# A change to a kernel

A Trainium2 kernel in Tile. Each change is traced through the code before it is run; then its result is given, and at the end why.

## The inputs

From the reference program:

~~~python
D_MODEL = 1024
BATCH = 1
SEQ = 512
DEPTH = 2
CHUNK = 128
N_MIXERS = 2
N_SGU_LAYERS = (DEPTH + 1) // 2
N_RET_LAYERS = DEPTH // 2
EPS = 1e-6
SGU_WIDTH = D_MODEL
SGU_GROUPS = 8
SGU_GROUP_DIM = SGU_WIDTH // SGU_GROUPS
RET_HEADS = 4
RET_QK_DIM = D_MODEL // RET_HEADS
RET_V_DIM = 2 * D_MODEL // RET_HEADS
RET_QK_WIDTH = RET_HEADS * RET_QK_DIM
RET_V_WIDTH = RET_HEADS * RET_V_DIM
RET_IN_WIDTH = 2 * RET_QK_WIDTH + 2 * RET_V_WIDTH
ROPE_BASE = 10000.0
FFN_HIDDEN = -(-8 * D_MODEL // (3 * 256)) * 256
kernel_name = "hybrid_sgu_retention_trunk"
_drawn_inputs = setup_inputs
def setup_inputs(seed: int = 0) -> dict:
    key = jax.random.key(seed)
    ks = jax.random.split(key, 16)
    f32 = jnp.float32
    def nrm(k, shape, scale):
        return jax.random.normal(k, shape, f32) * scale
    na, nb = N_SGU_LAYERS, N_RET_LAYERS
    x = jax.random.normal(ks[0], (BATCH, SEQ, D_MODEL), f32)
    positions = jnp.broadcast_to(jnp.arange(SEQ, dtype=jnp.int32), (BATCH, SEQ))
    return {
        "x": x,
        "positions": positions,
        "mix_norm_g": 1.0 + nrm(ks[1], (DEPTH, D_MODEL), 0.02),
        "ffn_norm_g": 1.0 + nrm(ks[2], (DEPTH, D_MODEL), 0.02),
        "final_norm_g": 1.0 + nrm(ks[3], (D_MODEL,), 0.02),
        "sgu_w_in": nrm(ks[4], (na, D_MODEL, 2 * SGU_WIDTH), D_MODEL ** -0.5),
        "sgu_w_s": nrm(ks[5], (na, SGU_GROUPS, CHUNK, CHUNK), CHUNK ** -0.5),
        "sgu_b_s": 1.0 + nrm(ks[6], (na, SGU_GROUPS, CHUNK), 0.02),
        "sgu_ln_g": 1.0 + nrm(ks[7], (na, SGU_WIDTH), 0.02),
        "sgu_ln_b": nrm(ks[8], (na, SGU_WIDTH), 0.02),
        "sgu_w_out": nrm(ks[9], (na, SGU_WIDTH, D_MODEL), SGU_WIDTH ** -0.5),
        "ret_w_in": nrm(ks[10], (nb, D_MODEL, RET_IN_WIDTH), D_MODEL ** -0.5),
        "ret_gn_g": 1.0 + nrm(ks[11], (nb, RET_V_WIDTH), 0.02),
        "ret_w_out": nrm(ks[12], (nb, RET_V_WIDTH, D_MODEL), RET_V_WIDTH ** -0.5),
        "ffn_w_gu": nrm(ks[13], (DEPTH, D_MODEL, 2 * FFN_HIDDEN), D_MODEL ** -0.5),
        "ffn_w_down": nrm(ks[14], (DEPTH, FFN_HIDDEN, D_MODEL), FFN_HIDDEN ** -0.5),
    }
def setup_inputs(seed=0):
    import zlib
    import numpy as np
    out = dict(_drawn_inputs(seed))
    spreads = {}
    factors = {'ffn_norm_g': 2.939,
     'final_norm_g': 3.003,
     'sgu_b_s': 3.881,
     'sgu_ln_g': 5.808,
     'sgu_ln_b': 6.458,
     'ret_gn_g': 7.015}
    for name, (base, spread) in spreads.items():
        noise = np.random.default_rng([zlib.crc32(name.encode()), seed]).standard_normal(out[name].shape)
        drawn = base * np.exp(spread * noise) if base else spread * noise
        out[name] = __import__('jax').numpy.asarray(drawn.astype(out[name].dtype))
    for name, factor in factors.items():
        out[name] = (out[name] * factor).astype(out[name].dtype)
    return out
~~~

## The kernel

This version passes the check below. Parts that the changes do not touch are left out, as marked.

~~~python
from contextlib import ExitStack
import concourse.bass as bass
import concourse.tile as tile
from concourse import mybir
from concourse.masks import make_identity
from concourse._compat import with_exitstack
F32 = mybir.dt.float32
F32R = mybir.dt.float32r
I32 = mybir.dt.int32
AF = mybir.ActivationFunctionType
ALU = mybir.AluOpType
PSUM = bass.MemoryType.PSUM
P = 128
T = 512
D = 1024
# ... lines 16 to 29 left out
N_GEN = 38
N_TMP = 5
# ... lines 32 to 34 left out
def inv2pi_parts():
    parts, rest, bit = [], INV2PI_EXACT, 14
    for _ in range(5):
        whole = rest >> (EXACT_BITS - bit)
        parts.append(float(whole) * 2.0 ** -bit)
        rest -= whole << (EXACT_BITS - bit)
        bit += 12
    return parts
EXACT_BITS = 96
INV2PI_EXACT = 0x28BE60DB9391054A7F09D5F4
from contextlib import nullcontext
class Job:
    def __init__(self, run, steps=(), work=True):
        self.run, self.steps, self.work = run, list(steps), work
class Chain:
    going = []
    def __init__(self, *steps):
        self.steps = list(steps)
        self.step()
        Chain.going.append(self)
    def step(self):
        if self.steps:
            self.steps.pop(0)()
    def finish(self):
        while self.steps:
            self.step()
    @staticmethod
    def all_step():
        going, Chain.going = Chain.going, []
        for c in going:
            c.step()
        Chain.going = [c for c in going + Chain.going if c.steps]
def pipeline(jobs):
    weighted = [j for j in jobs if j.steps]
    leads = sorted({n for j in weighted for n, _ in j.steps})
    at = dict.fromkeys(leads, 0)
    done = 0
    for job in jobs:
        for n in leads if done else leads[::-1]:
            while at[n] < min(len(weighted), done + n):
                for m, step in weighted[at[n]].steps:
                    if m == n:
                        step()
                at[n] += 1
        if job.steps:
            done += 1
# ... lines 81 to 97 stand in the diff
        return gen.tile(list(shape), dtype, tag="g", name=name)
    def XT(name, shape=(P, KD, T)):
        return xp.tile(list(shape), F32R, tag="x", name=name)
    def TMP(name):
        return tmp.tile([P, T], F32, tag="t", name=name)
    ps_free = [0, 1, 2, 3]
    ps_held = []
    def PS(name, shape=(P, 2, T)):
        s = ps_free.pop(0)
        t = psp.tile(list(shape), F32, tag=f"ps{s}", name=name)
        ps_held.append((t, s))
        return t
    def done(*tiles):
        for t in tiles:
            i = next(i for i, (u, _) in enumerate(ps_held) if u is t)
            ps_free.append(ps_held.pop(i)[1])
    def f32(t):
        return t.bitcast(F32)
    jobs = []
    def then(fn, work=False):
        jobs.append(Job(fn, work=work))
    late = []
    def late_one():
# ... lines 121 to 127 stand in the diff
    nc.gpsimd.memset(eps, EPS)
    onesr = const.tile([P, P], F32R, name="onesr")
    nc.vector.tensor_copy(onesr, ones)
    nc.scalar.activation(const.tile([P, 1], F32, name="first"), ones[:, 0:1], AF.Gelu_apprx_tanh)
    wake = PS("wake")
    for _ in range(WAKE):
        nc.tensor.matmul(wake[:, 0, 0:P], ones, ones, start=True, stop=True)
    done(wake)
    rows_in = {}
    def load_rows(queue, name, *srcs):
        n = sum(w.shape[0] * w.shape[1] for w in srcs) // P
        rows_in[name] = const.tile([n, P], F32, name=f"{name}_rows")
        r = 0
        for w in srcs:
            k = w.shape[0] * w.shape[1] // P
            queue.dma_start(rows_in[name][r:r + k], w.rearrange("l (m p) -> (l m) p", p=P))
            r += k
    def rows_to_cols(name):
        n = rows_in[name].shape[0]
        ps = PS(f"{name}_ps")
        nc.tensor.transpose(ps[:, 0, 0:n], rows_in[name], ident[0:n, 0:n])
        cols = const.tile([P, n], F32, name=f"{name}_cols")
        nc.vector.tensor_copy(cols, ps[:, 0, 0:n])
        done(ps)
        return lambda m: cols[:, m:m + 1]
    def fetch_tile(name, w, k0, nk, slices):
        wr = G(f"wr_{name}")
        c = 0
        for c0, n in slices:
            src = w[k0 * P:(k0 + nk) * P, c0:c0 + n].rearrange("(a p) n -> p a n", p=P)
            nc.sync.dma_start(wr[:, 0:nk, c:c + n], src)
            c += n
        return wr
    def halves(src, name, nk=2, cols=None, shape=(P, 2, T)):
        wh, wl = G(f"wh_{name}", F32R, shape), G(f"wl_{name}", F32R, shape)
        h, l, s = wh[:, 0:nk, :], wl[:, 0:nk, :], src[:, 0:nk, :]
        def high():
            if cols is None:
                nc.scalar.activation(h, s, AF.Copy)
            else:
                for a in range(nk):
                    nc.scalar.activation(h[:, a, :], s[:, a, :], AF.Copy, scale=cols[a])
        def low():
            if cols is None:
# ... lines 172 to 176 left out
    class Weights:
        def __init__(self, name, w, k0, slices, col_of=None):
            self.name, self.w, self.k0, self.slices = name, w, k0, slices
            self.cols = None if col_of is None else [col_of(k0 + a) for a in range(2)]
# ... lines 181 to 192 left out
    X = xpool.tile([P, NC, D], F32, name="X")
    def project_t(name, w, slices, evac, col_of=None, halves=(), mid=None):
        ws = [Weights(f"{name}_{kp}", w, 2 * kp, slices, col_of) for kp in range(KD // 2)]
        ps = []
        def run(kp, t0, t1):
            if not ps:
                ps.extend(PS(f"ps_{name}_{i}") for i in range(2))
            for m in range(4):
                o = ps[m // 2][:, m % 2, t0:t1]
                for a in range(2):
                    k = 2 * kp + a
                    sl = slice(m * P, (m + 1) * P)
                    first = k == 0 and (t1 == T)
                    three(o, ws[kp].h[:, a, sl], ws[kp].l[:, a, sl], xn["h"][:, k, t0:t1], xn["l"][:, k, t0:t1],
                          first, k == KD - 1)
        for kp in range(KD // 2):
            if halves:
                jobs.append(ws[kp].job(lambda kp=kp: run(kp, H, T)))
                if kp in halves:
                    then(late_one)
            else:
                jobs.append(ws[kp].job(lambda kp=kp: run(kp, 0, T)))
            if mid and kp in mid:
                then(mid[kp])
        rest = []
        if halves:
            for kp in range(KD // 2):
                rest.append(Job(lambda kp=kp: run(kp, 0, H)))
                if mid and ("h", kp) in mid:
                    rest.append(Job(mid["h", kp], work=False))
        rest.append(Job(lambda: (evac(ps), done(*ps)), work=False))
# ... lines 224 to 226 left out
    def project_n(name, w, slices, evac, col_of=None):
# ... lines 228 to 234 left out
        for kp in range(KD // 2):
            jobs.append(ws[kp].job(lambda kp=kp: run(kp)))
        then(lambda: (evac(ps), done(*ps)))
# ... lines 238 to 243 left out
    ORDER = ("P1", "P7", "P6", "Q4", "P5", "P2", "P3")
    LATER = ("P1", "P7", "P6", "P2", "P5", "Q4", "P3")
    FIRST = ("P1", "P2", "P7", "P6", "P5", "Q4", "P3")
    SPREAD = ("P1", "P7", "P6", "P2", "Q4", "P5", "P3")
# ... lines 248 to 250 left out
    def seven(name, w, groups, c1, c2, A, evac, mid=None, look=3, turned=False, order=ORDER, dma=(), onto=(),
              tied=(), early=0, apart=False, behind=1, wide=T):
        behind = {"P6": 1 if order is ORDER else 2, "Q4": 2} if wide < T else {"Q4": behind} if "P6" in onto else {}
# ... lines 254 to 256 left out
        asks = [(p, g) for p in order for g in range(len(groups))]
# ... lines 258 to 264 left out
        def load(p, b, g, s, nk):
            raw[p, b, g, s] = G(f"wr_{name}_{p}{b}_{g}_{s}", F32, (P, per, wide))
            nc.sync.dma_start(raw[p, b, g, s][:, 0:nk, :], source(b, g, s, nk))
        def add(p, b, g, s, nk):
            nc.gpsimd.dma_start(raw[p, 0, g, s][:, 0:nk, :], source(b, g, s, nk), accum_op=ALU.add)
        def fetch(p, g, s, nk):
            bs = BLOCKS[p]
            def first():
                load(p, bs[0], g, s, nk)
                raw[p, 0, g, s] = raw[p, bs[0], g, s]
            def second(b):
                return lambda: load(p, b, g, s, nk)
            if p in dma:
                n = len(bs) - 1
                return [(ADD + STEP * (n - 1) + LOAD, first)] + [
                    (ADD + STEP * (n - 1 - i), lambda b=b: add(p, b, g, s, nk)) for i, b in enumerate(bs[1:])]
            if p in FROM:
                return [(FETCH, second("21"))] if p == "Q4" and p not in onto else []
            if p == "P5":
                return [(FETCH, first)]
            return [(FETCH, first)] + [(FETCH, second(b)) for b in bs[1:]]
        def prepare(p, g, s, nk):
            lows = {}
            def plus(a, b):
                a, b = raw[a][:, 0:nk, :], raw[b][:, 0:nk, :]
                nc.vector.tensor_tensor(a, a, b, ALU.add)
            def total():
# ... lines 292 to 295 left out
                elif p == "P5":
                    plus((p, 0, g, s), ("P1", "11", g, s))
                elif p == "P6" and p not in onto:
                    plus((p, 0, g, s), ("P1", "11", g, s))
                elif p == "Q4" and p not in onto:
                    plus((p, 0, g, s), (p, "21", g, s))
            def high():
                parts[p, g, s], high_, lows[0] = halves(raw[p, 0, g, s], f"{name}_{p}_{g}_{s}", nk, shape=(P, per, wide))
                high_()
            def low():
                lows[0]()
                for q in onto:
                    if FROM[q] == p:
                        add(p, BLOCKS[q][-1], g, s, nk)
            return ([] if p in dma else [(SUM, total)]) + [(HIGH, high), (PREP, low)]
# ... lines 311 to 315 left out
        def matmuls(p, g, s, nk, c):
# ... lines 317 to 320 left out
            first = p in opens and (g, s) == steps[0][0:2]
            last = p in closes and (g, s, nk) == steps[-1]
            if not turned:
                for a in range(nk):
                    mm = three(o[:, c, :], ah[:, s + a, cs], al[:, s + a, cs], wh[:, a, :], wl[:, a, :],
                               first and a == 0, last and a == nk - 1)
                return mm
            for m in range(2 * c, min(2 * c + 2, wide // P)):
                ms = slice(m * P, (m + 1) * P)
                for a in range(nk):
                    three(o[:, m, :], wh[:, a, ms], wl[:, a, ms], ah[:, s + a, :], al[:, s + a, :],
                          first and a == 0 and m == 2 * c, last and a == nk - 1)
        def run(i):
            p, (g, s, nk) = order[i // len(steps)], steps[i % len(steps)]
            if apart and p == "P3" and i % len(steps) == 0:
                acc.update({("W", c): PS(f"W{c}_{name}") for c in range(2)})
            elif p in opens and i % len(steps) == 0:
                acc[chain[p]] = PS(f"{chain[p]}_{name}", (P, wide // P, H) if turned else (P, 2, T))
            if s == 0:
                j = asks.index((p, g))
                for q in asks[j:j + (1 if order is FIRST and p in FIRST[:2] or tied and i == 0 else look)]:
                    A(*q, ask=True)
            n = i % len(steps)
            if p != order[-1]:
                for c in range(2):
                    with tc.issue_after(xn["turned"].ins) if (p, n) in tied and c == 0 else nullcontext():
# ... lines 347 to 351 left out
            elif n < len(steps) - by_chunk:
                for c in range(2):
                    matmuls(p, g, s, nk, c)
            elif n == len(steps) - 1:
                for c in range(2):
                    with tc.issue_after(mm.ins) if apart and c == 1 else nullcontext():
# ... lines 358 to 366 left out
        return [Job(lambda i=i: run(i), [(n + early - behind.get(p, 0), step) for n, step in fetch(p, *st_)]
                    + [(n - behind.get(p, 0), step) for n, step in prepare(p, *st_)])
                for i, (p, st_) in enumerate((p, st_) for p in order for st_ in steps)]
    def rows(k0, n):
        return [(list(range(k0, k0 + n // 2)), list(range(k0 + n // 2, k0 + n)))]
    def combos(name, quarter, sizes):
        made = {}
        sums = {}
        def new(n, g, dtype=F32):
            return G(f"{name}_{n}_{g}", dtype, (P, 4, H))[:, 0:sizes[g], :]
        def summed(n, g, a, b, op, dst=None):
            sums[n, g] = new(n, g) if dst is None else sums[dst, g]
            nc.vector.tensor_tensor(sums[n, g], a, b, op)
        def A(p, g, ask=False):
            if (p, g) not in made:
                sign = -1.0 if p in ("P5", "P3") else 1.0
                h, l = new(f"{p}h", g, F32R), new(f"{p}l", g, F32R)
# ... lines 384 to 387 left out
                def total():
                    if p == "P7":
                        summed("S3", g, quarter(g, 0, 0), quarter(g, 1, 0), ALU.subtract)
                    elif p == "P6":
                        summed("S1", g, quarter(g, 1, 0), quarter(g, 1, 1), ALU.subtract)
                        summed("S2", g, sums["S1", g], quarter(g, 0, 0), ALU.subtract)
                    elif p == "P3":
                        summed("S4", g, sums["S2", g], quarter(g, 0, 1), ALU.add, "S2")
                def high():
                    nc.scalar.activation(h, src(), AF.Copy, scale=sign)
# ... lines 398 to 402 left out
                made[p, g] = Chain(*([total] if p in ("P7", "P6", "P3") else []), high, low), (h, l)
            chain, hl = made[p, g]
            if not ask:
                chain.finish()
            return hl
        return A
    def into_x(name, w, groups, A, ready=None, mid=None, look=3, halves=(0, 1), apart=False):
        norm = chunk_norm(name, ready, with_gain if apart else None) if ready else None
# ... lines 411 to 415 left out
        def dma_plus(q, i, j, ps, sign):
            t = G(f"{q}_{name}")
            nc.scalar.activation(t, ps, AF.Copy, scale=sign)
            nc.gpsimd.dma_start(X[:, 2 * i:2 * i + 2, j * T:(j + 1) * T], t, accum_op=ALU.add)
        def evac(p, acc, c):
            if p == "P1" and by_dma:
                dma_plus("s1", 0, 0, acc["X"], 1.0)
            elif p == "P1":
                t, q = G(f"s1_{name}"), X[:, 2 * halves[0]:2 * halves[0] + 2, 0:T]
                Chain(lambda: nc.scalar.activation(t, acc["X"], AF.Copy), lambda: nc.vector.tensor_tensor(q, q, t, ALU.add))
            elif p == "P7" and by_dma:
                dma_plus("s7", 1, 1, acc["Y"], -1.0)
            elif p == "P7":
                plus(1, 1, acc["Y"], ALU.subtract)
            elif p == "P6":
                plus(1, 0, acc["X"], ALU.add)
            elif p in ("Q4", "P5"):
                j, ps, op = (0, acc["Y"], ALU.add) if p == "Q4" else (1, acc["X"], ALU.subtract)
                last = norm and order.index(p) > order.index("P5" if p == "Q4" else "Q4")
# ... lines 435 to 441 left out
            elif p == "P2":
                plus(0, 0, acc["Z"], ALU.add)
# ... lines 444 to 446 left out
            elif norm:
                plus(0, 1, acc["W", c] if apart else acc["X"], ALU.subtract, (c,))
                norm(c, 1)
            elif c == 1:
                plus(0, 1, acc["X"], ALU.subtract)
        mid = dict(mid or {})
        n = sum((len(up) + 1) // 2 for up, low in groups)
        order = SPREAD if apart else ORDER if norm else LATER
        if norm and not apart:
            for at in (("P2", n - 2), ("P2", n - 1)):
                mid[at] = late_one
        if n > 2:
            made = seven(name, w, groups, 0, T, A, evac, mid, look, order=order, dma=("P7",), onto=("P6", "Q4"), apart=apart,
                  behind=1 if apart else 2)
        elif norm:
            made = seven(name, w, groups, 0, T, A, evac, mid, look, order=order, dma=("P7", "P5"), onto=("P6",), early=7)
        else:
            made = seven(name, w, groups, 0, T, A, evac, mid, look, order=order, dma=("P7", "P5"), onto=("Q4",))
        jobs.extend(made)
    def rsqrt_cols(src, n, scale, name):
        def new(q, bufs=2):
            return small.tile([P, n], F32, tag=f"{q}{n}", name=f"{q}_{name}", bufs=bufs)
        a = new("ra")
        nc.vector.tensor_scalar(a, src, scale, EPS, ALU.mult, ALU.add)
# ... lines 471 to 498 left out
    def chunk_norm(name, ready, half=None):
# ... lines 500 to 544 left out
    def normed(name, g, more=None):
        gt = []
        def ready(c, r):
            if not gt:
                gt.append(gain_tile(f"g_{name}", g))
            xs = G(f"xs_{name}_{c}", F32, (P, D))
            nc.vector.scalar_tensor_tensor(xs, X[:, c, :], r, gt[0], ALU.mult, ALU.mult)
            def turn_late():
                with tc.high_priority():
                    ps = turn(c, xs, name, more)
                done(ps)
            late.append(turn_late)
# ... lines 557 to 566 left out
    def xA(name):
# ... lines 568 to 571 left out
        def total(p):
# ... lines 573 to 618 left out
    def finish(c, r):
        for j in range(2):
            js = slice(j * T, (j + 1) * T)
            if (c, j) in gained:
                o = gained[c, j]
                if c == 1:
                    nc.vector.tensor_scalar(o, o, r, None, ALU.mult)
                else:
                    nc.scalar.activation(o, o, AF.Copy, scale=r)
            else:
                o = TMP(f"o{c}_{j}")
                nc.vector.scalar_tensor_tensor(o, X[:, c, js], r, fin[0][:, js], ALU.mult, ALU.mult)
            (nc.scalar if c == 0 else nc.sync).dma_start(out[c * P:(c + 1) * P, js], o)
# ... lines 632 to 680 left out
    def rotary_tables():
# ... lines 682 to 713 left out
        total = G("turns")[:, 0, :]
        nc.vector.scalar_tensor_tensor(total, al, parts[2], low, ALU.mult, ALU.add)
        yield
        for t, part in ((ah, parts[2]), (al, parts[1]), (ah, parts[1]), (al, parts[0]), (ah, parts[0])):
# ... lines 718 to 720 left out
            nc.vector.tensor_tensor(s, total, f, ALU.add)
            frac(s, total)
            yield
        quarter = TMP("quarter")
        nc.vector.tensor_scalar(quarter, total, 0.25, None, ALU.add)
        quarter = frac(quarter, TMP("quarter_turns"))
        nc.scalar.activation(CS[:, 1, :], total, AF.Sin, scale=TWOPI)
# ... lines 728 to 740 left out
    nc.sync.dma_start(add_b, sgu_b_s.rearrange("l g t -> l (g t)").to_broadcast([P, GROUPS * P]))
    R = G("R0")[:, 0, :]
    def prepare_mix():
        ps = PS("wsT", (P, GROUPS, P))
        for g in range(GROUPS):
            nc.tensor.transpose(ps[:, g, :], wsn[:, g, :], ident)
# ... lines 747 to 751 left out
    def prepare_bias():
# ... lines 753 to 755 left out
        for g in range(GROUPS):
            nc.vector.scalar_tensor_tensor(add_b[:, g, :], ps[:, g, :], lnb_col(g), add_b[:, g, :], ALU.mult, ALU.add)
        done(ps)
    def normalize_v():
        mv = small.tile([P, NC, 2], F32, tag="mv", name="mv", bufs=1)
# ... lines 761 to 779 left out
    def gate_u(j, ps):
# ... lines 781 to 790 left out
        if j == 1:
            nc.scalar.activation(small.tile([P, 1], F32, tag="root", name="root"), u[:, 0:1], AF.Square)
            nc.scalar.activation(small.tile([P, 1], F32, tag="root", name="root2"), eps, AF.Sqrt)
    def mix(j, half):
        for i in (2 * half, 2 * half + 1):
# ... lines 796 to 802 left out
            nc.vector.scalar_tensor_tensor(
                mx[g // 2][:, g % 2, :].rearrange("p (c t) -> p c t", t=P), ps[:, i % 2, :].rearrange("p (c t) -> p c t", t=P),
                lng_col(g), add_b[:, None, g, :].to_broadcast([P, NC, P]), ALU.mult, ALU.add)
# ... lines 806 to 813 left out
    def feed_forward(l, ready):
# ... lines 815 to 818 left out
        def hidden(u, i):
            gates[u].finish()
            return hq[u][i]
        def hidden_end(part, i):
            gates[4].finish()
            gates[5].finish()
            return he[part][i][:, 0:3, :]
        xparts = xA(f"f{l}")
        def unit(u, mid=None, order=LATER, tied=()):
            st_ = {}
            n = 2 if u == 5 else 4
            def copy(key, src):
                st_[key] = G(f"{key}_{l}_{u}", F32, (P, 4, H))[:, 0:n, :]
                nc.scalar.activation(st_[key], src, AF.Copy)
            def product(i, r, g, ms):
                if u < 4:
                    parts = [(hq[u][i][:, ms, :], ms)]
                elif u == 4:
# ... lines 837 to 841 left out
            def evac(p, acc, c):
# ... lines 843 to 846 left out
                elif p == "P1":
# ... lines 848 to 850 left out
                elif p == "P6":
                    copy("u2", acc["X"])
                elif p in ("Q4", "P2"):
                    a, ps = (st_["u2"], acc["Y"]) if p == "Q4" else (st_["s1"], acc["Z"])
                    gates[u] = Chain(lambda: nc.vector.tensor_tensor(a, a, ps, ALU.add),
                          lambda: nc.scalar.activation(a, a, AF.Silu),
                          *([lambda: product(0, st_["y7"], a, slice(0, n))] if p == "Q4" else []))
                elif p == "P5":
                    nc.vector.tensor_tensor(st_["y7"], st_["y7"], acc["X"], ALU.add)
                    if u == 5:
                        he.extend([[G(f"he{l}_{a}_{i}", F32, (P, 4, H)) for i in range(2)] for a in range(2)])
                elif p == "P3" and n == 4:
                    product(1, acc["X"], st_["s1"], slice(2 * c, 2 * c + 2))
                elif c == 1:
                    product(1, acc["X"], st_["s1"], slice(0, 2))
            first = order is FIRST
            c1, wide = (u * T, T) if u < 5 else (20 * P, 2 * P)
            return seven(f"gu{l}_{u}", w, rows(0, KD), c1, FF + c1, xparts, evac, mid, turned=True, order=order,
                         dma=("P7", "P5") if u == 0 else ("P7",), onto=("P6", "Q4") if u == 0 else ("Q4",) if u < 5 else (),
                         tied=tied, early=0 if u < 5 else 2, wide=wide)
        t = [list(range(4 * u, 4 * u + 4)) for u in range(5)]
        A = [combos(f"h{l}_0", lambda g, i, j: hidden(j, 1 - i), (4,)),
# ... lines 873 to 875 left out
        one = unit(0, order=FIRST)
        two = unit(1, {("P7", 1): lambda: A[0]("P1", 0, ask=True), ("P5", 0): lambda: A[0]("P7", 0, ask=True), ("P3", 1): lambda: A[0]("P6", 0, ask=True)},
                   order=FIRST, tied=(("P1", 0),))
        opened(one, two, xparts)
        jobs.extend(two[4:])
# ... lines 881 to 885 left out
        into_x(f"dn{l}_1", ffn_w_down[l], [(t[2], t[3]), ([16, 17, 20], [18, 19, 21])], A[1], ready, look=5, apart=ready is finish)
# ... lines 887 to 890 left out
    def rotate(ps, name, dst=None):
        cb = CS[:, 0:1, :].to_broadcast([P, 2, T])
        sb = CS[:, 1:2, :].to_broadcast([P, 2, T])
# ... lines 894 to 896 left out
        def rest():
            nc.vector.tensor_tensor(tc_[:, 0, :], tc_[:, 0, :], ts_[:, 1, :], ALU.subtract)
            nc.vector.tensor_tensor(tc_[:, 1, :], tc_[:, 1, :], ts_[:, 0, :], ALU.add)
        h, l = G(f"{name}h", F32R), G(f"{name}l", F32R)
        return (h, l), (rest, lambda: nc.scalar.activation(h, tc_, AF.Copy),
                        lambda: nc.vector.tensor_tensor(l, tc_, f32(h), ALU.subtract))
    OFF = (0, 512, 0, 896)
    def head(hd):
        st_ = {}
        ready = []
# ... lines 907 to 911 left out
        def project_qk(mid):
# ... lines 913 to 915 left out
            def copy(q, ts, src, sign=1.0):
                if q not in r:
                    r[q] = G(f"r{q}{hd}")
                nc.scalar.activation(r[q][:, :, ts], src, AF.Copy, scale=sign)
            def plus(q, ts, src, op):
                nc.vector.tensor_tensor(r[q][:, :, ts], r[q][:, :, ts], src, op)
            def evac(p, acc, c):
                if p == "P1":
                    copy("q", later, acc["X"])
                elif p == "P7":
                    copy("k", sooner, acc["Y"], -1.0)
                elif p == "P6":
                    copy("q", sooner, acc["X"])
                elif p == "Q4":
                    plus("q", sooner, acc["Y"], ALU.add)
                elif p == "P5":
                    plus("k", sooner, acc["X"], ALU.subtract)
                elif p == "P2":
                    plus("q", later, acc["Z"], ALU.add)
# ... lines 935 to 937 left out
                elif c == 1:
                    copy("k", later, acc["X"], -1.0)
                    st_["qk"].append(rotate(r["k"], f"k{hd}", r["k"]))
            jobs.extend(seven(f"qk{hd}", rw, rows(0, KD), hd * 2 * P, D + hd * 2 * P, xparts, evac, mid, turned=True, order=ORDER,
                              dma=("P7", "P5"), early=2, wide=2 * P))
# ... lines 943 to 945 left out
        def ready_to_score():
            st_["s"] = [(G(f"{n}{hd}", F32R, (P, W2)), const.tile([P, H], F32R, tag=n, name=f"{n}2_{hd}")) for n in ("sh", "sl")]
        def scores(i):
            dec = st_["qk"][0]
            for _, chain in st_["qk"][1:]:
                chain.finish()
# ... lines 952 to 962 left out
            ready.append(Chain(lambda: nc.vector.tensor_tensor(s[:, 0:n], o, dec[:, 0:n], ALU.mult),
                               lambda: nc.scalar.activation(h, s[:, 0:n], AF.Copy),
# ... lines 965 to 967 left out
        def evac(p, acc, c):
            if p == "P1":
                st_["s1"] = G(f"s1_{hd}")
                nc.scalar.activation(st_["s1"], acc["X"], AF.Copy)
            elif p == "P7":
                st_["y7"] = G(f"y7_{hd}")
                nc.scalar.activation(st_["y7"], acc["Y"], AF.Copy)
            elif p == "P6":
                st_["u2"] = G(f"u2_{hd}")
                nc.scalar.activation(st_["u2"], acc["X"], AF.Copy)
            elif p in ("Q4", "P2"):
# ... lines 979 to 981 left out
                ready.append(Chain(lambda: nc.vector.tensor_tensor(r, r, ps, ALU.add),
                                   lambda: nc.scalar.activation(h, r, AF.Copy),
                                   lambda: nc.vector.tensor_tensor(l, r, f32(h), ALU.subtract)))
                st_["v", i] = h, l
            elif p == "P5":
                y, g = st_["y7"], G(f"sg{hd}_0")
                st_["g", 0] = g
                ready.append(Chain(lambda: nc.vector.tensor_tensor(y, y, acc["X"], ALU.add),
# ... lines 990 to 994 left out
        def values():
            for chain in ready:
                chain.finish()
            sh, sl = st_["s"]
            ss = small.tile([P, NC], F32, tag="oss", name=f"oss{hd}")
            o = [None, None]
            for i in (1, 0):
                o = PS(f"pv{hd}_{i}")
                for a in (1, 0):
                    t = 2 * i + a
                    for b in range(t + 1):
                        vh, vl = st_["v", b // 2]
                        c0 = OFF[b] + (t - b) * P
                        h, l = (s_[b == 2][:, c0:c0 + P] for s_ in (sh, sl))
                        three(o[:, a, :], h, l, vh[:, b % 2, :], vl[:, b % 2, :], b == 0, b == t)
                    sq = TMP(f"osq{hd}_{t}")
                    nc.scalar.activation(sq, o[:, a, :], AF.Square, accum_out=ss[:, t:t + 1])
                ro = norm_factor(ss[:, 2 * i:2 * i + 2], T, f"o{hd}_{i}")
                for a in (1, 0):
                    g = st_["g", i][:, a, :]
                    nc.vector.scalar_tensor_tensor(g, o[:, a, :], ro[:, a:a + 1], g, ALU.mult, ALU.mult)
                done(o)
        def turn_z():
            for i in (1, 0):
                zq[hd][i] = G(f"z{hd}_{i}", F32, (P, 4, H))
                ps = PS(f"zT{hd}_{i}", (P, 4, H))
                for m in range(4):
                    for a in range(2):
                        nc.tensor.transpose(ps[:, m, a * P:(a + 1) * P], st_["g", i][:, a, m * P:(m + 1) * P], ident)
                for m in range(4):
                    nc.scalar.activation(zq[hd][i][:, m, :], ps[:, m, :], AF.Copy, scale=gn_col(4 * hd + m))
                done(ps)
        def first(mid):
            return project_t(f"qk{hd}", rw, ((hd * 256, 256), (D + hd * 256, 256)), after_qk, halves=(0, 2), mid=mid)
        def second(mid=None, between=()):
            made = seven(f"vg{hd}", rw, rows(0, KD), 2 * D + hd * T, 4 * D + hd * T, xparts, evac,
                  {("P7", 0) if hd == 0 else ("P1", 1): lambda: rotated(0), ("P7", 1): lambda: rotated(1),
                   ("P2", 1): lambda: (ready_to_score(), scores(0), scores(1)),
                   ("P5", 1): lambda: (scores(2), scores(3)), **(mid or {})}, order=LATER, dma=("P7", "P5"), onto=("P6", "Q4") if between else ("Q4",),
                  tied=(("P1", 1),) if between else ())
            jobs.append(made[0])
            if between:
                then(late_one)
            jobs.append(made[1])
            jobs.extend(between)
            jobs.extend(made[2:])
            if hd < 3:
                then(values)
        return first, project_qk, second, turn_z, values
    outA = combos("z", lambda g, i, j: zq[2 * g + j][i], (4, 4))
    heads = [head(hd) for hd in range(HEADS)]
    for hd, (first, project_qk, second, turn_z, values) in enumerate(heads):
        rest = ()
        if hd == 0:
            rest = first({("h", 0): lambda: xparts("P7", ask=True), ("h", 1): lambda: xparts("P5", ask=True), ("h", 2): lambda: xparts("P6", ask=True),
                   ("h", 3): lambda: xparts("P3", ask=True)})
        else:
            project_qk({("P6", 0): heads[hd - 1][3]})
        second({("P6", 1): lambda: outA("P1", 0, ask=True), ("Q4", 0): lambda: outA("P7", 0, ask=True), ("Q4", 1): lambda: outA("P6", 0, ask=True)} if hd == 3 else None, rest)
    t = [list(range(4 * hd, 4 * hd + 4)) for hd in range(HEADS)]
    into_x("ro", ret_w_out[0], [(t[0], t[1]), (t[2], t[3])], outA, normed("f1", ffn_g[1:2], raw_copy("f1")),
# ... lines 1056 to 1061 stand in the diff
    import numpy as np
    half = 128
    invf = (1.0 / (10000.0 ** (np.arange(half) / half))).astype(np.float32).reshape(half, 1)
    log_gamma = np.log1p(-(2.0 ** (-5.0 - np.arange(HEADS)))).astype(np.float32).astype(np.float64)
    diff = (np.arange(T)[None, :] - np.arange(P)[:, None]).astype(np.float64)
    table = np.where(diff >= 0, np.exp(log_gamma[:, None, None] * np.maximum(diff, 0.0)), 0.0) / 16.0
    return {"invf": invf, "decay": table.astype(np.float32)}
def kernel(**inputs):
    import numpy as np
    import concourse.bacc as bacc
    from concourse.bass_utils import run_bass_kernel_spmd
    nc = bacc.Bacc("TRN2", target_bir_lowering=False, num_devices=1, dynamic_dma_scratch_size=2048)
    arrays = {n: np.ascontiguousarray(inputs[n]) for n in _INS}
    arrays["x"] = arrays["x"].reshape(T, D)
    arrays |= _constants()
    arrays = {f"in_{n}": a for n, a in arrays.items()}
    args = [nc.dram_tensor(n, a.shape, mybir.dt.from_np(a.dtype), kind="ExternalInput").ap() for n, a in arrays.items()]
    args.append(nc.dram_tensor("out_0", (T, D), F32, kind="ExternalOutput").ap())
    with tile.TileContext(nc, schedule_with_timeline_sim=True) as tc:
        trunk(tc, *args)
    r = run_bass_kernel_spmd(nc, [arrays], core_ids=[0])
    return np.asarray(r.results[0]["out_0"]).reshape(1, T, D)
~~~

## The check

Each version is built for the chip and then run in the instruction-level simulator with its race detector on. The run must end, and the outputs must be finite and agree with the reference within bounds. A version can fail by a data race, a semaphore race, a deadlock, NaN or inf, wrong values, a read of memory that it has not written, or a refusal by the build. The simulator fills memory that was never written with NaN and refuses most reads of bytes that still belong to an earlier tile. Tile gives a tile its slot at its first write; tiles of one tag take their slots in the order in which the code first writes them, while other ready work may be reordered; a deadlock over slots is found when the kernel is built. The race detector takes semaphore waits and drains, with what follows from them, as order. Queue order serves between TensorE's matmuls and transposes, except in the row-tile case below; on another engine it does not order a compute instruction's write after an earlier compute instruction's read, whatever the distance. It also counts as data races, when nothing orders them, two engines on one PSUM bank and 32-partition quadrant, reads included; two matmuls from different row tiles of one tiling mode into one bank and quadrant; and two Pool instructions in which different Q7 cores both read or both write the same 16 partitions, the cores being counted from each operand's start partition. A wait on an engine's compute instruction covers its earlier compute instructions. Most reads of SBUF or PSUM bytes last written under another tensor's name are refused, padding included.

## Change 1, to the kernel above

~~~diff
--- before.py
+++ after.py
@@ -81,17 +81,380 @@
         if job.work:
             Chain.all_step()
         job.run()
+ENGINE_OF = {"tensor": "PE", "vector": "DVE", "scalar": "ACT", "gpsimd": "POOL", "sync": "SP"}
+BANK = 512
+RESULT = 35
+TO_PE = 55
+HW_DMAS = 8
+class Virtual:
+    def __init__(self, rec, pool, shape, dtype, tag, name, bufs, psum):
+        import numpy as np
+        self.rec, self.pool, self.dims, self.dtype, self.tag, self.name, self.bufs = rec, pool, list(shape), dtype, tag, name, bufs
+        free = 1
+        for n in self.dims[1:]:
+            free *= n
+        self.grain = BANK if psum else max(1, free // 64)
+        self.index = np.broadcast_to(np.arange(free).reshape([1] + self.dims[1:]), self.dims)
+        self.users, self.left, self.real, self.history, self.granted = [], 0, None, [], None
+        self.first = None
+    def view(self):
+        return View(self, self.index, ())
+    def __getitem__(self, key):
+        return self.view()[key]
+    def __getattr__(self, name):
+        if name.startswith("_"):
+            raise AttributeError(name)
+        return getattr(View(self, self.index, ()), name)
+    def realize(self):
+        if self.real is None:
+            extra = {} if self.bufs is None else {"bufs": self.bufs}
+            if self.tag is not None:
+                extra["tag"] = self.tag
+            self.real = self.pool.real.tile(self.dims, self.dtype, name=self.name, **extra)
+        return self.real
+class View:
+    def __init__(self, tile, index, path):
+        self.tile, self.index, self.path = tile, index, path
+    @property
+    def shape(self):
+        return list(self.index.shape)
+    def __getitem__(self, key):
+        return View(self.tile, self.index[key], self.path + (("item", key),))
+    def rearrange(self, *a, **k):
+        return View(self.tile, self.index, self.path + (("rearrange", a, k),))
+    def bitcast(self, *a):
+        return View(self.tile, self.index, self.path + (("bitcast", a, {}),))
+    def to_broadcast(self, *a):
+        return View(self.tile, self.index, self.path + (("to_broadcast", a, {}),))
+    def realize(self):
+        t = self.tile.realize()
+        for step in self.path:
+            t = t[step[1]] if step[0] == "item" else getattr(t, step[0])(*step[1], **step[2])
+        return t
+    def mask(self):
+        import numpy as np
+        m = 0
+        for i in np.unique(self.index[0].ravel() // self.tile.grain):
+            m |= 1 << int(i)
+        return m
+    def width(self):
+        n = 1
+        for k in self.index.shape[1:]:
+            n *= k
+        return n
+class Pool:
+    def __init__(self, rec, real, bufs, psum):
+        self.rec, self.real, self.bufs, self.psum = rec, real, bufs, psum
+    def tile(self, shape, dtype, tag=None, name=None, bufs=None):
+        return Virtual(self.rec, self, shape, dtype, tag, name, bufs, self.psum)
+class Op:
+    __slots__ = ("n", "engine", "call", "before", "after", "tiles", "new", "busy", "took", "table", "kind", "start", "end",
+                 "late", "left", "ready", "ins", "what", "slow", "then")
+class Recorder:
+    def __init__(self, tc):
+        self.tc, self.real = tc, tc.nc
+        self.ops, self.held = [], {}
+        for attr in ENGINE_OF:
+            setattr(self, attr, EngineProxy(self, attr))
+    def pool(self, real, bufs, psum=False):
+        return Pool(self, real, bufs, psum)
+    def add(self, engine, call, reads, writes, what, busy, took, table=None, kind=None, slow=0):
+        op = Op()
+        op.n, op.engine, op.call, op.what, op.busy, op.took, op.table, op.kind = len(self.ops), engine, call, what, busy, took, table, kind
+        op.before, op.after, op.then, op.tiles, op.new, op.ins, op.slow = set(), [], [], [], [], None, slow
+        seen = set()
+        for views, w in ((reads, False), (writes, True)):
+            for v in views:
+                t, m = v.tile, v.mask()
+                for q, qm, qw in t.history:
+                    if q is not op and (w or qw) and qm & m:
+                        op.before.add(q)
+                if id(t) not in seen:
+                    seen.add(id(t))
+                    op.tiles.append(t)
+                    t.users.append(op)
+                    if t.first is None:
+                        t.first = op
+                        op.new.append(t)
+                        if t.pool.psum:
+                            was = self.held.get(t.tag)
+                            self.held[t.tag] = t
+                            op.before.update(was.users if was else ())
+        for views, w in ((reads, False), (writes, True)):
+            for v in views:
+                t, m = v.tile, v.mask()
+                if w:
+                    t.history = [h for h in t.history if h[1] & ~m]
+                t.history.append((op, m, w))
+        for q in op.before:
+            (q.then if q.engine == engine == "PE" else q.after).append(op)
+        self.ops.append(op)
+        return op
+    def issue_after(self, ins):
+        return nullcontext()
+    def high_priority(self):
+        return nullcontext()
+class EngineProxy:
+    def __init__(self, rec, attr):
+        self.rec, self.attr, self.real = rec, attr, getattr(rec.real, attr)
+    def __getattr__(self, name):
+        real = getattr(self.real, name)
+        if not callable(real):
+            return real
+        def call(*args, **kwargs):
+            return self.rec.record(self.attr, name, args, kwargs)
+        return call
+def as_view(a):
+    return a.view() if isinstance(a, Virtual) else a
+def real_of(a):
+    return a.realize() if isinstance(a, (Virtual, View)) else a
+def record(self, attr, name, args, kwargs):
+    args = [as_view(a) for a in args]
+    kwargs = {k: as_view(a) for k, a in kwargs.items()}
+    writes, reads = [], []
+    if "out" in kwargs:
+        writes.append(kwargs["out"])
+    elif args:
+        writes.append(args[0])
+    if "accum_out" in kwargs:
+        writes.append(kwargs["accum_out"])
+    if "accum_op" in kwargs:
+        reads.append(args[0])
+    reads += [a for a in args[1:] if isinstance(a, View)]
+    reads += [a for k, a in kwargs.items() if isinstance(a, View) and k not in ("out", "accum_out")]
+    writes = [w for w in writes if isinstance(w, View)]
+    engine = ENGINE_OF[attr]
+    table = kind = None
+    slow = 0
+    n = writes[0].width() if writes else reads[0].width()
+    psum = any(r.tile.pool.psum for r in reads)
+    if name == "dma_start":
+        kind = "add" if "accum_op" in kwargs else "load" if writes else "store"
+        size = n * 4 * (writes or reads)[0].shape[0]
+        busy = {"SP": 450, "POOL": 1200, "ACT": 100}[engine]
+        took = busy
+        slow = max(60, size * (2 if kind == "add" else 1) * 1350 // 524288)
+    elif name == "transpose":
+        busy, took = 109, 275
+    elif engine == "PE":
+        n = args[2].width()
+        busy = 4 * n // 2.4 if args[2].tile.dtype == F32 else max(60, n / 2.4 + 13.5)
+        busy = int(busy)
+        took = busy + 166
+    elif engine == "DVE":
+        inputs = [r for r in reads if r.width() > 1 or n == 1]
+        two = name in ("tensor_tensor", "scalar_tensor_tensor", "bn_stats") or psum
+        busy = int(66 + (1.042 if two else 0.524) * (reads[0].width() if name == "bn_stats" else n))
+        if name == "scalar_tensor_tensor" and isinstance(args[2], View):
+            busy += 60
+        took = busy + 84
+    elif engine == "ACT":
+        func = args[2]
+        busy = int(90 + 0.835 * n) + (95 if "accum_out" in kwargs else 0)
+        took = busy + 120 + (95 if "accum_out" in kwargs else 0)
+        table = None if func in (AF.Copy, AF.Square) else str(func)
+    else:
+        busy = took = int(100 + 1.4 * n)
+    fn = getattr(getattr(self.real, attr), name)
+    def call():
+        return fn(*[real_of(a) for a in args], **{k: real_of(a) for k, a in kwargs.items()})
+    what = f"{name} {(writes or reads)[0].tile.name}"
+    return self.add(engine, call, reads, writes, what, busy, took, table, kind, slow)
+Recorder.record = record
+LAND = 2200
+MARGIN = 600
+TABLE = 1290
+def backward(ops, lazy, total, gap):
+    import heapq
+    events, serial = [], 0
+    free, pending = {}, {}
+    need, left = {}, {}
+    def post(back, op):
+        nonlocal serial
+        serial += 1
+        heapq.heappush(events, (back, serial, op))
+    def settle(op):
+        for q in op.before:
+            if q.engine != "PE":
+                need[q] = min(need.get(q, total), op.late - gap(op, q))
+                left[q] -= 1
+                if left[q] == 0:
+                    ready(q)
+    def ready(q):
+        place = "dma" if q.kind else q.engine
+        by = need.get(q, total) - (MARGIN if q.kind else q.took - q.busy)
+        pending.setdefault(place, []).append((q, total - by))
+        post(total - by, None)
+    for op in ops:
+        if op.engine != "PE":
+            left[op] = len(op.after)
+    for op in reversed(ops):
+        if op.engine == "PE":
+            post(total - op.late, op)
+        elif not op.after:
+            ready(op)
+    while events:
+        back, _, op = heapq.heappop(events)
+        if op is not None:
+            settle(op)
+        if events and events[0][0] == back:
+            continue
+        for place, queue in pending.items():
+            if free.get(place, back) > back:
+                continue
+            able = [q for q, at in queue if at <= back]
+            if not able:
+                continue
+            q = max(able, key=lambda o: (lazy[o], o.n))
+            queue[:] = [e for e in queue if e[0] is not q]
+            length = q.slow if q.kind else q.busy
+            free[place] = back + length
+            post(free[place], None)
+            q.late = total - back - length - (LAND + q.busy if q.kind else 0)
+            post(total - q.late, q)
+def order_of(rec, report=None):
+    import heapq
+    ops = rec.ops
+    at = 0
+    for op in ops:
+        op.late = None
+        if op.engine == "PE":
+            op.late = at
+            at += op.busy
+    total = at
+    def gap(op, q):
+        return TO_PE if q.engine == "PE" else RESULT
+    def issue_to_landing(op):
+        return op.busy + LAND + op.slow + MARGIN
+    lazy = {}
+    for op in reversed(ops):
+        by = min([lazy[q] - gap(op, q) for q in op.after], default=total)
+        if op.engine == "PE":
+            lazy[op] = op.late
+        else:
+            lazy[op] = by - (issue_to_landing(op) if op.kind else op.took)
+    backward(ops, lazy, total, gap)
+    classes = {}
+    for op in ops:
+        for t in op.new:
+            if t.tag is not None:
+                classes.setdefault((id(t.pool), t.tag), []).append(t)
+    waiting, slots, of_tile = {}, {}, {}
+    for key, tiles in classes.items():
+        tiles.sort(key=lambda t: min((o.late, o.n) for o in t.users))
+        waiting[key], slots[key] = tiles[::-1], tiles[0].bufs or tiles[0].pool.bufs
+        for t in tiles:
+            of_tile[id(t)] = key
+            t.granted = None
+    for op in ops:
+        op.left, op.ready, op.start, op.end = len(op.before), 0, None, None
+        for t in op.tiles:
+            t.left = len(t.users)
+    now = 0
+    events = []
+    busy_until = dict.fromkeys(ENGINE_OF.values(), 0)
+    queue = {e: [] for e in busy_until}
+    dma_free = 0
+    flying = {"hw": [], "sw": []}
+    table = None
+    ends = {}
+    serial = 0
+    def post(time, what):
+        nonlocal serial
+        serial += 1
+        heapq.heappush(events, (time, serial, what))
+    def grant():
+        for key, tiles in waiting.items():
+            while tiles and slots[key]:
+                slots[key] -= 1
+                tiles.pop().granted = now
+    for op in ops:
+        if not op.left:
+            queue[op.engine].append(op)
+    grant()
+    finished = 0
+    def can(op):
+        return op.left == 0 and op.ready <= now and all(t.tag is None or t.granted is not None for t in op.tiles)
+    def finish(op):
+        nonlocal finished
+        finished += 1
+        for q in op.after:
+            q.left -= 1
+            q.ready = max(q.ready, now + gap(op, q))
+            if q.left == 0:
+                queue[q.engine].append(q)
+                post(q.ready, None)
+        for t in op.tiles:
+            t.left -= 1
+            if t.left == 0 and t.tag is not None:
+                slots[of_tile[id(t)]] += 1
+        grant()
+    post(0, None)
+    while events:
+        now, _, what = heapq.heappop(events)
+        if what is not None:
+            finish(what)
+        if events and events[0][0] == now:
+            continue
+        for e in queue:
+            while busy_until[e] <= now:
+                op = None
+                if e == "PE":
+                    op = min((o for o in queue[e] if can(o)), key=lambda o: o.n, default=None)
+                else:
+                    for o in queue[e]:
+                        if can(o):
+                            if o.kind:
+                                fly = flying["sw" if e == "POOL" else "hw"]
+                                if len(fly) >= HW_DMAS and fly[-HW_DMAS] > now:
+                                    continue
+                            cost = o.late + (3 * TABLE if o.table and o.table != table else 0)
+                            if op is None or (cost, o.n) < best:
+                                op, best = o, (cost, o.n)
+                if op is None:
+                    break
+                queue[e].remove(op)
+                for q in op.then:
+                    q.left -= 1
+                    if q.left == 0:
+                        queue["PE"].append(q)
+                op.start = now
+                held = op.busy
+                if op.table and op.table != table:
+                    table = op.table
+                    held += TABLE
+                busy_until[e] = now + held
+                post(busy_until[e], None)
+                if op.kind:
+                    begin = max(now + op.busy + LAND - 300, dma_free)
+                    dma_free = begin + op.slow
+                    op.end = dma_free + 300
+                    fly = flying["sw" if e == "POOL" else "hw"]
+                    fly.append(op.end)
+                    post(op.end, None)
+                else:
+                    op.end = now + held - op.busy + op.took
+                post(op.end, op)
+    if finished < len(ops):
+        stuck = [o for o in ops if o.start is None]
+        raise RuntimeError(f"no order: {len(stuck)} left at {now}, first {[(o.what, o.engine, o.left) for o in stuck[:8]]} "
+                           f"{ {k[1]: (slots[k], len(w)) for k, w in waiting.items() if w} }")
+    if report is not None:
+        report(ops, total, now)
+    return sorted(ops, key=lambda o: (o.start, o.n))
+def emit(rec):
+    with rec.tc.manual_schedule():
+        for op in order_of(rec):
+            op.call()
 @with_exitstack
 def trunk(ctx, tc, x, positions, mix_g, ffn_g, fin_g, sgu_w_in, sgu_w_s, sgu_b_s, sgu_ln_g, sgu_ln_b,
           sgu_w_out, ret_w_in, ret_gn_g, ret_w_out, ffn_w_gu, ffn_w_down, invf, decay, out):
-    nc = tc.nc
-    const = ctx.enter_context(tc.tile_pool(name="const", bufs=1))
-    xpool = ctx.enter_context(tc.tile_pool(name="xpool", bufs=1))
-    gen = ctx.enter_context(tc.tile_pool(name="gen", bufs=N_GEN))
-    xp = ctx.enter_context(tc.tile_pool(name="xp", bufs=2))
-    tmp = ctx.enter_context(tc.tile_pool(name="tmp", bufs=N_TMP))
-    small = ctx.enter_context(tc.tile_pool(name="small", bufs=2))
-    psp = ctx.enter_context(tc.tile_pool(name="psp", bufs=1, space=PSUM))
+    rec = Recorder(tc)
+    nc, tc = rec, rec
+    def pool(name, bufs, **space):
+        return rec.pool(ctx.enter_context(rec.tc.tile_pool(name=name, bufs=bufs, **space)), bufs, bool(space))
+    const, xpool, gen, xp = pool("const", 1), pool("xpool", 1), pool("gen", N_GEN), pool("xp", 2)
+    tmp, small, psp = pool("tmp", N_TMP), pool("small", 2), pool("psp", 1, space=PSUM)
     W2 = 2 * T
     H = T // 2
     def G(name, dtype=F32, shape=(P, 2, T)):
@@ -121,7 +484,7 @@
         if late:
             late.pop(0)()
     ident = const.tile([P, P], F32, name="ident")
-    make_identity(nc, ident)
+    rec.add("POOL", lambda: make_identity(rec.real, ident.realize()), [], [ident.view()], "identity", 600, 600)
     ones = const.tile([P, P], F32, name="ones")
     nc.gpsimd.memset(ones, 1.0)
     eps = const.tile([P, 1], F32, name="eps")
@@ -1056,6 +1419,7 @@
            {("P1", 1): heads[3][4], ("P7", 1): heads[3][3]})
     feed_forward(1, finish)
     pipeline(jobs)
+    emit(rec)
 _INS = ["x", "positions", "mix_norm_g", "ffn_norm_g", "final_norm_g", "sgu_w_in", "sgu_w_s", "sgu_b_s", "sgu_ln_g",
         "sgu_ln_b", "sgu_w_out", "ret_w_in", "ret_gn_g", "ret_w_out", "ffn_w_gu", "ffn_w_down"]
 def _constants():
~~~

### Trace

1. The diff, hunk by hunk.
- Hunk 1a adds `Virtual`, `View` and `Pool`, which are symbolic tiles with a byte mask of `grain = BANK` (512 fp32) for PSUM and `free // 64` for SBUF.
- Hunk 1b adds `Recorder.add` and `record`, which collect every engine call with `before`, `after` and `then` edges. `issue_after` and `high_priority` become `nullcontext()`.
- Hunk 1c adds `backward`, `order_of` and `emit`. These form a list scheduler with modelled slots per (pool, tag), and replay the calls under `manual_schedule()`, sorted by `(o.start, o.n)`.
- Hunk 1d wraps the same pools with the same `bufs` (gen 38, xp 2, tmp 5, small 2, psp 1, tags ps0 to ps3).
- Hunk 2 records `make_identity` as one POOL op writing `ident`.
- Hunk 3 calls `emit(rec)` after `pipeline(jobs)`.

2. What the replay order decides. Tile tracks read and write dependencies from the order in which calls are traced, and that order is now the sorted list. Tile still generates the semaphores. A data edge missing in `add` could therefore be traced in the wrong order, and could show as a refused read, a stale read or a wrong value rather than as a race. Each kind of edge is tested below.

3. Are writes and reads classified correctly? The write is `args[0]` for `dma_start(dst, src)`, `matmul(out, ...)`, `activation(out, ...)`, `memset` and `transpose`. Reads are the Views in `args[1:]` and in keywords, which catches `scale=cols[a]`, `scale=r` and the pointer `r` in `tensor_scalar(o, o, r, None, ...)`.
- The store `dma_start(out[...], o)` has a real DRAM destination. The `writes` filter drops it, `kind` becomes "store", and `o` stays a read.
- `accum_out=ss[:, t:t + 1]` is appended to both writes and excluded from reads.
- `accum_op` adds `args[0]` to reads. In `add` and `dma_plus` that argument is an SBUF View.
- A bare tile such as `ones` becomes a View through `as_view`.

No printed call writes an operand outside these slots.

4. Are the masks wide enough? `X` is (128, 4, 1024), so free is 4096 and the grain is 64. `X[:, 0:2, 512:1024]` sets bits 8 to 15 and 24 to 31, exactly its columns. `ss` is (128, 4) with grain 1, one bit per column. `rearrange`, `bitcast` and `to_broadcast` keep the index of the view they are applied to, so the mask does not shrink. A slice taken after a shape-changing `rearrange` would index the old shape; the printed rearranges in `mix` come last in their chains. `mask` uses `index[0]` and ignores partitions, which only adds edges.

5. Can pruning lose an edge? A write drops every history entry its mask covers: `if h[1] & ~m`. The writer was itself ordered after those entries, since `qm & m` held. A later reader depends on the writer, so order carries by transitivity within a grain. In `load_rows`, the sources write `rows_in[name][r:r + k]` with identical masks; each waits for the one before it, and the transpose waits for the last. For a 128-column transpose into `zT` (grain 512), each PE write replaces the previous one, and PE-to-PE edges chain them. The ScalarE copy of `ps[:, m, :]` thus follows the last write of that bank.

6. Does the sort keep the edges? A non-PE edge releases its consumer in `finish`, at `now + gap`, so the consumer starts later than the producer's end. A PE-to-PE edge in `op.then` releases at the producer's start, but `busy_until[e] = now + held` with `busy` of at least 60 delays the next start. Every producer therefore sorts before its consumer.

7. Accumulation flags. Do `start` and `stop` keep their order? In `matmuls` with `turned`, `m = 2c` and `m = 2c + 1` share one bank (two rows of 256 fp32), and only `m == 2 * c` opens it. Both writes carry the same bank bit, so the write-after-write edge keeps source order. The same holds for `run(kp, H, T)` before `run(kp, 0, H)` in `project_t`. The Trainium skill, "PSUM — Partial Sum Buffer", states that the first-matmul flag clears the bits of the whole bank. Matmuls that do move past each other through `min(... can(o))` lie in different banks, so none clears another's bits.

8. PSUM slots. Each tag ps0 to ps3 has one slot of two banks. `op.before.update(was.users if was else ())` places a new tile's first op after all users of the previous tile of that tag recorded so far. The suspicion is a user recorded later: `Chain(...)` in the "Q4"/"P2" branch of `evac` reads `ps`. `Chain.__init__` runs `self.step()` at once, and in the printed chains the PSUM read is the first step (`tensor_tensor(a, a, ps, ...)`, `activation(t, acc["X"], ...)`). Independently of this, `grant` hands out the slot only when `t.left == 0`, and `left` is set from the final `len(t.users)`. Two engines reading one bank get no edge in `add`; Tile's bank tracking serialises that pair.

9. SBUF slots on replay. Could 39 tiles of tag "g" be open at once? A tile is granted before its first op starts and freed in `finish` after its last user ends. At any point of the sorted list at most 38 "g" tiles, 5 "t" tiles or 2 "x" tiles have users both before and after. Real tiles are created in `realize` in that list's order, so the first writes per tag follow it. Every slot wait points at calls earlier in the list, which excludes a cycle. Untagged `const` tiles pass `name=self.name`, and tagged `sh`, `sl` form one-slot classes.

10. Can `order_of` itself get stuck? Grants follow `tiles.sort(key=... min((o.late, o.n) ...))`, strictly in that order. In `backward`, a producer's `late` is at most its consumer's `late` minus gap and duration, and PE ops keep source order, so within a chain the grant order agrees with data order. A stall needs all slots held by tiles whose users wait on an ungranted tile. The weight fetches are placed as late as the PE order allows, which keeps the live count low. The DMA serialisation in `backward` can pull fetches earlier, and the number live among 38 cannot be counted by hand. `RuntimeError("no order")` stays possible but is not shown.

11. Every non-PE op receives a `late`: `left[op] = len(op.after)`, and all consumers of a non-PE op sit in `after`. PE ops are posted once each and call `settle`. The sort key therefore never compares `None`.

12. Builder interface. `xn["turned"].ins` and `mm.ins` read the `ins` slot, set to `None` in `add`. `shape` is served by `View.shape`. `ident` gets its write edge in hunk 2, ahead of the first transpose. The lines of `three`, `turn`, `chunk_norm` and `rsqrt_cols` are left out, so their use of the proxy is not traced. How `manual_schedule()` treats the traced order is not traced here. Space is unchanged: same pools, tags and shapes.

13. Weighing. No printed line produces a certain fault. The possible ones are a stall in `order_of` at build, a proxy mismatch in omitted lines, and a missed edge giving a stale read. The riskiest new access is the reuse of a PSUM tag under the reordered trace, closed by `op.before.update(was.users ...)` together with `if t.left == 0 and t.tag is not None: slots[...] += 1`. The forecast is that this version passes.

Verdict before the run: it passes the check (chance of passing: 66 in 100).

### Result

The version passed the check. It also gave the right result on a Trainium2 chip.

## Why change 1 passed

A near version deadlocked:

~~~text
DeadlockException: Deadlock detected!
Tile wh_gu0_1_Q4_0_2_1977 (needed by I-1978, InstActivation from kernel.py::260) is waiting for a slot of tag 'g' of pool 'gen' (bufs=38); all of that tag's slots are held by s1_0_0_1467, s1_0_1_1753, u2_0_0_1835, wh_gu0_0_P3_0_0_1708, wh_gu0_0_P3_0_2_1729, wh_gu0_1_P5_0_0_1869, wh_gu0_1_P5_0_2_1918, wh_gu0_1_P6_0_0_1846, wh_gu0_1_P6_0_2_1857, wh_gu0_1_P7_0_0_1787, wh_gu0_1_P7_0_2_1797, wh_gu0_1_Q4_0_0_1947, wl_gu0_0_P3_0_0_1731, wl_gu0_0_P3_0_2_1745, wl_gu0_1_P5_0_0_1892, wl_gu0_1_P5_0_2_1932, wl_gu0_1_P6_0_0_1866, wl_gu0_1_P6_0_2_1879, wl_gu0_1_P7_0_0_1802, wl_gu0_1_P7_0_2_1817, wl_gu0_1_Q4_ [cut]
[cut]
~~~

From that version to this one (the hunks that bear on the fault; 2 others are left out):

~~~diff
--- before.py
+++ after.py
@@ -306,5 +342,5 @@
     waiting, slots, of_tile = {}, {}, {}
     for key, tiles in classes.items():
-        tiles.sort(key=lambda t: (t.first.late, t.first.n))
+        tiles.sort(key=lambda t: min((o.late, o.n) for o in t.users))
         waiting[key], slots[key] = tiles[::-1], tiles[0].bufs or tiles[0].pool.bufs
         for t in tiles:
@@ -339,5 +375,5 @@
     finished = 0
     def can(op):
-        return op.left == 0 and op.ready <= now and all(t.tag is None or t.granted is not None for t in op.new)
+        return op.left == 0 and op.ready <= now and all(t.tag is None or t.granted is not None for t in op.tiles)
     def finish(op):
         nonlocal finished
~~~

The weakest place is the slot count of tag "g". `order_of` models 38 slots, and `emit` replays its order. The rule comes from the check's description and the message, not from the Trainium skill: Tile assigns a slot at a tile's first write. The model is sound only if no call touches a tile before its grant. This line ensures that: `all(t.tag is None or t.granted is not None for t in op.tiles)`.

The near version tested only `op.new`, which holds a tile solely for its first recorded user. Writers of disjoint masks have no edge between them, as with `wr[:, 0:nk, c:c + n]`, `h[:, a, :]` and `zq[hd][i][:, m, :]`. A later-recorded writer could therefore start first and take a real slot that the model had not counted. The model still found an order, so the message is Tile's `DeadlockException`, not "no order". `wh_gu0_1_Q4_0_2_1977`, granted in the model, found all 38 slots held, likely by tiles whose readers come later in the replay.

The new sort key `min((o.late, o.n) for o in t.users)` matches the stricter test: a tile queues by its earliest-needed user, not by `t.first`.

The holder list is cut, so the uncounted tile is not identified. That these two lines alone remove the deadlock: not run.

The trace in hindsight. Step 9 decided it. "A tile is granted before its first op starts" is true, but only through `op.tiles` in `can`, which the step never quoted. Step 13 ranked PSUM tag reuse as riskiest; the near version broke on the "g" slots.

Step 10 is false in "weight fetches are placed as late as the PE order allows". `late` only ranks ready calls and grants. `while tiles and slots[key]` fills every free slot at once, and a fetch starts once `can` holds, its queue is free, the `HW_DMAS` limit allows it and no other such call ranks before it, however far off its `late` is. Step 10 is also false in "a producer's `late` is at most its consumer's `late`" where the producer is a PE op. `settle` skips those (`if q.engine != "PE"`) and their `late` is a running sum of `busy`, so a call that reads a PE result can have the smaller `late`, and the grant order need not agree with data order there.

The result settles the "no order" stall and the proxy and `manual_schedule()` doubts. Step 12 rested on left-out lines, and step 4 on the unprinted `NC`.

To carry over. When a change replays a kernel in the order of its own slot model, check that every call touching a tagged tile waits for that tile's grant, not only the first recorded one. Writers of disjoint masks have no edge between them, and Tile takes the slot at whichever writes first.
